# A change to a kernel

A Trainium2 kernel in Tile for eight cores. Each change is traced through the code before it is run; then its result is given, and at the end why.

## The inputs

From the reference program:

~~~python
D_MODEL = 2048
BATCH = 1
SEQ = 256
DEPTH = 1
MIX_W = D_MODEL
DN_HEADS = 8
DN_HEAD_DIM = MIX_W // (2 * DN_HEADS)
DN_W = DN_HEADS * DN_HEAD_DIM
SB_HEADS = 8
SB_HEAD_DIM = MIX_W // (2 * SB_HEADS)
SB_W = SB_HEADS * SB_HEAD_DIM
CONV_K = 4
DN_CHUNK = 64
SB_BLOCK = 128
D_FF = ((8 * D_MODEL // 3 + 255) // 256) * 256
PLE_DIM = 256
RMS_EPS = 1e-6
L2_EPS = 1e-6
IN_SIZES = (DN_W, DN_W, DN_W, DN_W, DN_HEADS, DN_HEADS, SB_W, SB_W, SB_W)
IN_COLS = sum(IN_SIZES)
IN_SPLITS = tuple(int(s) for s in np.cumsum(IN_SIZES)[:-1])
kernel_name = "hybrid_deltanet_stickbreaking_macaron_block"
_drawn_inputs = setup_float32
def setup_float32(seed: int = 0) -> dict:
    key = jax.random.key(0)
    ks = jax.random.split(key, 24)
    f32 = jnp.float32
    nrm = lambda k, shape, fan_in: jax.random.normal(k, shape, f32) * (fan_in ** -0.5)
    gain = lambda k, shape: 1.0 + 0.02 * jax.random.normal(k, shape, f32)
    dt = jnp.exp(jax.random.uniform(ks[20], (DEPTH, DN_HEADS), f32, np.log(1e-3), np.log(1e-1)))
    return {
        "x": jax.random.normal(ks[0], (BATCH, SEQ, D_MODEL), f32),
        "p": jax.random.normal(ks[1], (DEPTH, BATCH, SEQ, PLE_DIM), f32),
        "ffn1_norm": gain(ks[2], (DEPTH, D_MODEL)),
        "ffn1_w_gu": nrm(ks[3], (DEPTH, D_MODEL, 2 * D_FF), D_MODEL),
        "ffn1_w_down": nrm(ks[4], (DEPTH, D_FF, D_MODEL), D_FF),
        "mix_norm": gain(ks[5], (DEPTH, D_MODEL)),
        "w_in": nrm(ks[6], (DEPTH, D_MODEL, IN_COLS), D_MODEL),
        "dn_conv": nrm(ks[7], (DEPTH, CONV_K, 3 * DN_W), CONV_K),
        "dn_a_log": jnp.log(jax.random.uniform(ks[8], (DEPTH, DN_HEADS), f32, 1.0, 16.0)),
        "dn_dt_bias": dt + jnp.log(-jnp.expm1(-dt)),
        "dn_out_norm": gain(ks[9], (DEPTH, DN_HEAD_DIM)),
        "w_out": nrm(ks[10], (DEPTH, MIX_W, D_MODEL), MIX_W),
        "ffn2_norm": gain(ks[11], (DEPTH, D_MODEL)),
        "ffn2_w_gu": nrm(ks[12], (DEPTH, D_MODEL, 2 * D_FF), D_MODEL),
        "ffn2_w_down": nrm(ks[13], (DEPTH, D_FF, D_MODEL), D_FF),
        "ple_norm": gain(ks[14], (DEPTH, D_MODEL)),
        "ple_w_gate": nrm(ks[15], (DEPTH, D_MODEL, D_MODEL), D_MODEL),
        "ple_w_proj": nrm(ks[16], (DEPTH, PLE_DIM, D_MODEL), PLE_DIM),
        "final_norm": gain(ks[17], (D_MODEL,)),
    }
def setup_float32(seed=0):
    import zlib
    import numpy as np
    out = dict(_drawn_inputs(seed))
    spreads = {}
    factors = {'ffn1_norm': 6.215,
     'mix_norm': 3.966,
     'dn_out_norm': 22.244,
     'ffn2_norm': 22.129,
     'ple_norm': 200.0,
     'final_norm': 22.538,
     'ple_w_gate': 30.872,
     'p': 8.0,
     'ple_w_proj': 8.0}
    for name, (base, spread) in spreads.items():
        noise = np.random.default_rng([zlib.crc32(name.encode()), seed]).standard_normal(out[name].shape)
        drawn = base * np.exp(spread * noise) if base else spread * noise
        out[name] = __import__('jax').numpy.asarray(drawn.astype(out[name].dtype))
    for name, factor in factors.items():
        out[name] = (out[name] * factor).astype(out[name].dtype)
    return out
def setup_inputs():
    return {k: jnp.asarray(v).astype(jnp.bfloat16) for k, v in setup_float32(0).items()}
~~~

## The kernel

This version passes the check below.

~~~python
import contextlib
import ml_dtypes
import numpy as np
from concourse import bass, mybir
BF = mybir.dt.bfloat16
HF = mybir.dt.float16
F32 = mybir.dt.float32
OP = mybir.AluOpType
AF = mybir.ActivationFunctionType
ALL8 = ("core_a", "core_b", "hbm")
GROUPS = [list(range(8))]
D = 2048
FF = 704
UO = FF + 64
NEG = -1.0e30
PAY = 129
ASC = 2.0 ** -4
OSC = 2.0 ** -4
FSC = 2.0 ** -8
NSC = (2.0 ** -2, 2.0 ** -6, 2.0 ** -11)
B = {"T4": 4, "RX": 2, "F2": 3, "S1": 5, "SH": 10, "H2": 5, "HH": 26}
def input_shard_spec():
    return {
        "ffn1_w_down": (None, ALL8, None),
        "ffn2_w_down": (None, ALL8, None),
        "mix_norm": (None, ALL8),
        "ffn2_norm": (None, ALL8),
        "ple_norm": (None, ALL8),
        "w_out": (None, None, ALL8),
        "ple_w_gate": (None, None, ALL8),
        "ple_w_proj": (None, None, ALL8),
        "final_norm": (ALL8,),
    }
def _constants():
    i = np.arange(128)
    p, f = i[:, None], i[None, :]
    c = {}
    c["ident"] = (p == f)
    c["triu"] = (p <= f)
    c["ntril"] = -1.0 * (p >= f)
    c["nones"] = -np.ones((128, 128))
    c["negL"] = np.where(p > f, 0.0, NEG)
    c["negU"] = np.where(p < f, 0.0, NEG)
    c["negUi"] = np.where(p <= f, 0.0, NEG)
    c["mU"] = (p < f)
    prev = 1
    for b in (2, 8, 32, 128):
        c["m%d" % b] = -1.0 * (((p // b) == (f // b)) & ((p // prev) != (f // prev)))
        prev = b
    names = list(c)
    return names, np.concatenate([c[n].astype(np.float32) for n in names], axis=1)
class Ev:
    def __init__(self):
        self.t = None
class Order:
    SEM = 0.2
    def __init__(self):
        self.now = self.end = 0.0
        self.free = {}
        self.ready = {}
        self.ev = {}
        self.q = []
        self.hi = False
    def e(self, name):
        return self.ev.setdefault(name, Ev())
    def set(self, name, t=None):
        self.e(name).t = max(self.now, self.end) if t is None else t
    def span(self, eng, dur, at=None):
        t = max(self.now if at is None else at, self.free.get(eng, 0.0)) + dur
        self.free[eng] = t
        return t
    def op(self, eng, fn, args, kw):
        aps = [a for a in (*args, *kw.values()) if hasattr(a, "free_size")]
        if not aps:
            return
        o, reads = aps[0], aps[1:]
        n = 1
        for d in o.shape[1:]:
            n *= d
        if eng == "pe":
            dur = 0.07 * n / 128 * (4 if reads[0].dtype == F32 else 1)
            dur = max(dur, 0.03)
        elif eng == "act":
            dur = 0.1 + 0.00083 * n
        elif eng == "dve":
            slow = fn in ("tensor_tensor", "scalar_tensor_tensor") or any(".PSUM" in str(a.space) or "PS" in str(a.space) for a in reads)
            dur = 0.065 + (0.00105 if slow else 0.00053) * n
        else:
            dur = 0.5
        t0 = self.now
        for a in reads:
            w = self.ready.get(a.tensor.name)
            if w:
                t0 = max(t0, w[0] + (0.0 if w[1] == eng else self.SEM))
        t = self.span(eng, dur, t0)
        for a in [o] + [kw[k] for k in ("accum_out",) if kw.get(k) is not None]:
            self.ready[a.tensor.name] = (t, eng)
        self.end = max(self.end, t)
    def coll(self, rcv, late=0.5):
        go = max(self.now + 0.9, self.free.get("pool", 0.0) + 0.3)
        t = self.span("dma", 1.5, go) + late
        self.free["pool"] = go
        self.ready[rcv.tensor.name if hasattr(rcv, "tensor") else rcv[:].tensor.name] = (t, "pool")
        return t - self.now
    def add(self, gen, late=0.0):
        self.q.append([0.0, late, gen, None])
    def run(self):
        while self.q:
            best = None
            for it in self.q:
                if it[3] is not None:
                    if it[3].t is None:
                        continue
                    it[0] = max(it[0], it[3].t)
                    it[3] = None
                if best is None or it[0] + it[1] < best[0] + best[1]:
                    best = it
            assert best is not None, "stuck"
            self.now = best[0]
            self.end = 0.0
            try:
                y = next(best[2])
            except StopIteration:
                self.q.remove(best)
                continue
            best[0] = max(self.now, self.end)
            if isinstance(y, str):
                best[3] = self.e(y)
            elif y is not None:
                best[0] = max(best[0], self.now + y)
class Eng:
    def __init__(self, order, real, name):
        self._o, self._r, self._n = order, real, name
    def __getattr__(self, fn):
        real = getattr(self._r, fn)
        def call(*a, **k):
            r = real(*a, **k)
            self._o.op(self._n, fn, a, k)
            return r
        return call
def kernel(tc, ins, outs):
    with contextlib.ExitStack() as st:
        _body(tc, ins, outs[0], st)
def _body(tc, ins, out, st):
    nc = tc.nc
    O = Order()
    V, S, G, T = (Eng(O, e, n) for e, n in ((nc.vector, "dve"), (nc.scalar, "act"), (nc.gpsimd, "pool"), (nc.tensor, "pe")))
    names, cdata = _constants()
    cdram = nc.inline_tensor(cdata.astype(ml_dtypes.bfloat16), name="kconst")
    pid = nc.sync.partition_id()
    ppid = nc.gpsimd.partition_id()
    pool = st.enter_context(tc.sbuf_pool(name="sb", bufs=1))
    wk = st.enter_context(tc.sbuf_pool(name="wk", bufs=2))
    pp = st.enter_context(tc.psum_pool(name="ps", bufs=8))
    ET = mybir.EngineType
    st.enter_context(tc.manual_schedule(engines={ET.SP, ET.PE, ET.Activation, ET.DVE}))
    SYNC = mybir.DependencyInfo(mybir.DependencyClass.Sync, mybir.DependencyReason.DATA)
    def psum():
        return pp.tile([128, 512], F32, tag="ps", name="ps")
    def s1(n="s1"):
        return wk.tile([128, 256], F32, tag="S1", bufs=B["S1"], name=n)
    def sh(n="sh", dt=F32):
        return wk.tile([128, 128], dt, tag="SH", bufs=B["SH"], name=n)
    def h2(n="h2"):
        return wk.tile([128, 2, 128], HF, tag="H2", bufs=B["H2"], name=n)
    def hh(n="hh"):
        return wk.tile([128, 128], HF, tag="HH", bufs=B["HH"], name=n)
    def f2(n="f2"):
        return wk.tile([128, 512], F32, tag="F2", bufs=B["F2"], name=n)
    def col(n):
        return wk.tile([128, 1], F32, tag="c_" + n, name=n)
    def flat(ap):
        return ap.rearrange("p c f -> p (c f)")
    S.preload_act_table_set("natural_log_exp_and_others")
    ident_bf = pool.tile([128, 128], BF, name="ident_bf")
    cst = pool.tile([128, len(names) * 128], F32, name="cst")
    x_sb = pool.tile([128, 2, D], BF, tag="X8", name="x_sb")
    xTa = pool.tile([128, 2, 16, 128], HF, tag="XT", name="xTa")
    xs = pool.tile([128, 2, 256], BF, tag="xs", name="xs")
    wi = pool.tile([128, 16, 6, 128], BF, name="wi")
    wv = pool.tile([128, 16, 130], BF, name="wv")
    hT = [pool.tile([128, 2, 128], F32, name="hT%d" % h) for h in range(2)]
    eps6 = pool.tile([128, 1], F32, name="eps6")
    V.memset(eps6[:], 1e-6)
    ones_bf = pool.tile([128, 128], BF, name="ones_bf")
    V.memset(ones_bf[:], 1.0)
    mhalf = pool.tile([128, 1], F32, name="mhalf")
    V.memset(mhalf[:], -0.5)
    n1r = pool.tile([16, 128], BF, name="n1r")
    n1 = pool.tile([128, 16], F32, name="n1")
    rows = pool.tile([32, 128], BF, name="rows")
    V.memset(rows[:], 0.0)
    rowsT = pool.tile([128, 32], F32, name="rowsT")
    hp = pool.tile([128, 2], BF, name="hp")
    wpj = pool.tile([128, 2, 256], BF, name="wpj")
    fbc = pool.tile([128, 256], BF, name="fbc")
    pre = pool.tile([128, 3, 260], HF, name="pre")
    V.memset(pre[:, :, 0:3], 0.0)
    kT = pool.tile([128, 2, 128], HF, name="kT")
    qT = pool.tile([128, 2, 128], HF, name="qT")
    skT = pool.tile([128, 2, 128], HF, name="skT")
    sqT = pool.tile([128, 2, 128], HF, name="sqT")
    sv = pool.tile([128, 2, 128], HF, name="sv")
    state = pool.tile([128, 128], HF, name="state")
    diag = pool.tile([128, 3, 4, 128], BF, name="diag")
    ident_h = pool.tile([128, 128], HF, name="ident_h")
    ident_s = pool.tile([128, 128], HF, name="ident_s")
    nws = pool.tile([128, 3, 2], F32, name="nws")
    hpf = pool.tile([128, 2], F32, name="hpf")
    nA = pool.tile([128, 1], F32, name="nA")
    triuA = pool.tile([128, 128], F32, name="triuA")
    pph = pool.tile([128, 2, 256], F32, name="pph")
    W = {}
    def C(n):
        k = names.index(n)
        return cst[:, k * 128:(k + 1) * 128]
    epsn = {}
    for sc in NSC + (FSC, 1.0):
        t = pool.tile([128, 1], F32, name="epsn%d" % len(epsn))
        V.memset(t[:], 1e-6 * sc * sc)
        epsn[sc] = t
    def rstd_col(src, sc, nm):
        r = col(nm)
        S.activation(r[:], src, AF.Ln, scale=sc * sc / D, bias=epsn[sc][:])
        S.activation(r[:], r[:], AF.Exp, scale=-0.5)
        return r
    def bcast_col(c, nm):
        ps = psum()
        T.matmul(ps[:, 0:128], c.to_broadcast([128, 128]), C("ident"), start=True, stop=True)
        r = sh(nm)
        S.copy(r[:], ps[:, 0:128])
        return r
    hist = []
    def ld(o, i, us, lag=None, ev=None):
        d = nc.sync.dma_start(out=o, in_=i)
        if lag and len(hist) >= lag:
            tc.add_manual_dep(d.ins, hist[-lag][0].ins.name, SYNC, reason="bounded dma queue")
            O.now = max(O.now, hist[-lag][1])
        t = O.span("dma", us, O.now + 1.3) + 1.5
        if us >= 0.5:
            hist.append((d, t))
        if ev:
            O.set(ev, t)
        yield 0.4
    def ldp(o, i):
        nc.gpsimd.dma_start(out=o, in_=i)
        O.span("pool", 1.0)
    xr = ins["x"][0].rearrange("(t p) d -> p t d", p=128)
    win = ins["w_in"][0].rearrange("(a p) n -> p a n", p=128)
    def loads():
        yield from ld(ident_bf[:], cdram[:, 0:128], 0.1)
        yield from ld(x_sb[:, 0], xr[:, 0], 1.6)
        yield from ld(n1r[:], ins["ffn1_norm"][0].rearrange("(a p) -> a p", p=128), 0.1, ev="x0")
        for j, n in enumerate(("mix_norm", "ffn2_norm", "ple_norm")):
            ldp(rows[2 * j:2 * j + 2, :], ins[n][0].rearrange("(c p) -> c p", p=128))
        for c in range(3):
            ldp(rows[6 + 4 * c:10 + 4 * c, :], ins["dn_conv"][0][:, bass.ds(ppid * 128 + c * 1024, 128)])
        ldp(rows[18:19, :], ins["dn_out_norm"][0:1, :])
        ldp(hp[:, 0:1], ins["dn_a_log"][0:1, bass.ds(ppid, 1)].to_broadcast([128, 1]))
        ldp(hp[:, 1:2], ins["dn_dt_bias"][0:1, bass.ds(ppid, 1)].to_broadcast([128, 1]))
        W["gu1"] = []
        wg = ins["ffn1_w_gu"][0].rearrange("(a p) n -> p a n", p=128)
        for i in range(4):
            t = pool.tile([128, 4, UO + FF], BF, tag="w1_%d" % i, name="w1_1_%d" % i)
            W["gu1"].append(t)
            for o in range(2):
                yield from ld(t[:, :, o * UO:o * UO + FF], wg[:, 4 * i:4 * i + 4, bass.ds(pid * FF + o * 8 * FF, FF)], 2.185,
                              ev="gu1_%d" % i if o else None)
            if i == 0:
                yield from ld(x_sb[:, 1], xr[:, 1], 1.6, ev="x1")
        cb = W["cb"] = wk.tile([128, len(names) * 128], BF, tag="T4", bufs=B["T4"], name="cb")
        yield from ld(cb[:], cdram[:], 1.2, ev="cst")
        W["dn1"] = []
        wd = ins["ffn1_w_down"][0]
        for q in range(4):
            t = pool.tile([128, 6, 512], BF, tag="w2_%d" % q, name="w2_1_%d" % q)
            V.memset(t[64:128, 5], 0.0)
            W["dn1"].append(t)
            yield from ld(t[:, 0:5], wd[0:640, q * 512:(q + 1) * 512].rearrange("(a p) n -> p a n", p=128), 1.986)
            yield from ld(t[0:64, 5], wd[640:704, q * 512:(q + 1) * 512], 0.2, ev="dn1_%d" % q)
            if q == 0:
                yield from ld(xs[:], xr[:, :, bass.ds(pid * 256, 256)], 0.4, ev="small")
        offs = [0, 1024, 2048, 3072, 4112, 5136]
        def wib(c):
            for hh in range(4):
                yield from ld(wi[:, 4 * hh:4 * hh + 4, c], win[:, 4 * hh:4 * hh + 4, bass.ds(pid * 128 + offs[c], 128)], 0.728, lag=4,
                              ev="wi%d" % c if hh == 3 else None)
        with nc.allow_non_contiguous_dma(reason="two columns of w_in"):
            yield from ld(wv[:, :, 128:129], win[:, :, bass.ds(pid + 4096, 1)], 0.9, lag=4)
            yield from ld(wv[:, :, 129:130], win[:, :, bass.ds(pid + 4104, 1)], 0.9, lag=4)
        for hh in range(4):
            yield from ld(wv[:, 4 * hh:4 * hh + 4, 0:128], win[:, 4 * hh:4 * hh + 4, bass.ds(pid * 128 + 6160, 128)], 0.728, lag=4,
                          ev="wv" if hh == 3 else None)
        yield from wib(1)
        yield from wib(0)
        for c in (2, 3, 5, 4):
            yield from wib(c)
        yield "gu1done"
        wo = W["wo"] = pool.tile([128, 16, 256], BF, tag="XT", name="wo")
        for hh in range(4):
            yield from ld(wo[:, 4 * hh:4 * hh + 4], ins["w_out"][0].rearrange("(a p) n -> p a n", p=128)[:, 4 * hh:4 * hh + 4], 0.8, lag=4,
                          ev="wo" if hh == 3 else None)
        wg = ins["ffn2_w_gu"][0].rearrange("(a p) n -> p a n", p=128)
        W["gu2"] = []
        for i in range(4):
            t = pool.tile([128, 4, UO + FF], BF, tag="w1_%d" % i, name="w1_2_%d" % i)
            W["gu2"].append(t)
            for o in range(2):
                for hh in range(4):
                    yield from ld(t[:, hh, o * UO:o * UO + FF], wg[:, 4 * i + hh, bass.ds(pid * FF + o * 8 * FF, FF)], 0.55, lag=4,
                                  ev="gu2_%d" % i if o and hh == 3 else None)
        yield "res"
        p_sb = W["p_sb"] = pool.tile([128, 2, 256], BF, tag="xs", name="p_sb")
        yield from ld(p_sb[:], ins["p"][0, 0].rearrange("(t p) d -> p t d", p=128), 0.4)
        yield from ld(wpj[:], ins["ple_w_proj"][0].rearrange("(a p) n -> p a n", p=128), 0.4)
        yield from ld(fbc[:], ins["final_norm"][:].rearrange("(o n) -> o n", o=1).to_broadcast([128, 256]), 0.2, ev="wp")
        yield "dn1done"
        W["dn2"] = []
        wd = ins["ffn2_w_down"][0]
        for q in range(4):
            t = pool.tile([128, 6, 512], BF, tag="w2_%d" % q, name="w2_2_%d" % q)
            V.memset(t[64:128, 5], 0.0)
            W["dn2"].append(t)
            yield from ld(t[:, 0:2], wd[0:256, q * 512:(q + 1) * 512].rearrange("(a p) n -> p a n", p=128), 0.8, lag=4)
            yield from ld(t[:, 2:5], wd[256:640, q * 512:(q + 1) * 512].rearrange("(a p) n -> p a n", p=128), 1.2, lag=4)
            yield from ld(t[0:64, 5], wd[640:704, q * 512:(q + 1) * 512], 0.2, ev="dn2_%d" % q)
        wgt = W["wgt"] = pool.tile([128, 16, 256], BF, tag="X8", name="wgt")
        for hh in range(8):
            yield from ld(wgt[:, 2 * hh:2 * hh + 2], ins["ple_w_gate"][0].rearrange("(a p) n -> p a n", p=128)[:, 2 * hh:2 * hh + 2], 0.5,
                          lag=4, ev="wgt" if hh == 7 else None)
    def misc():
        yield "cst"
        V.tensor_copy(cst[:], W["cb"][:])
        V.tensor_copy(ident_h[:], ident_bf[:])
        V.tensor_scalar(ident_s[:], ident_bf[:], 1.0 / ASC, None, OP.mult)
        O.set("cst_ok")
        yield "small"
        ps = psum()
        pb = ps[:].bitcast(BF)
        T.transpose(pb[:, 0:32], rows[:], ident_bf[0:32, 0:32])
        for h in range(2):
            for c in range(2):
                T.transpose(pb[:, 128 + h * 256 + c * 128:256 + h * 256 + c * 128], xs[:, h, c * 128:(c + 1) * 128], ident_bf[:])
        V.tensor_copy(rowsT[:], pb[:, 0:32])
        for h in range(2):
            V.tensor_copy(flat(hT[h][:]), pb[:, 128 + h * 256:384 + h * 256])
        O.set("res")
        for j in range(3):
            V.tensor_scalar(nws[:, j], rowsT[:, 2 * j:2 * j + 2], NSC[j], None, OP.mult)
        for c in range(3):
            for k in range(4):
                V.tensor_scalar(diag[:, c, k], ident_bf[:], rowsT[:, 6 + 4 * c + k:7 + 4 * c + k], None, OP.mult)
        V.tensor_copy(hpf[:], hp[:])
        yield "lnexp"
        S.activation(nA[:], hpf[:, 0:1], AF.Exp)
        V.tensor_scalar(triuA[:], C("triu"), nA[:], -1.0, OP.mult, OP.mult)
        yield "gu2a"
        pT = wk.tile([128, 2, 256], BF, tag="S1", bufs=B["S1"], name="pT")
        ps = psum()
        pb = ps[:].bitcast(BF)
        for t in range(2):
            for a in range(2):
                T.transpose(pb[:, (a * 2 + t) * 128:(a * 2 + t + 1) * 128], W["p_sb"][:, t, a * 128:(a + 1) * 128], ident_bf[:])
        V.tensor_copy(flat(pT[:]), pb[:, 0:512])
        ps = psum()
        for t in range(2):
            for a in range(2):
                T.matmul(ps[:, t * 256:(t + 1) * 256], pT[:, a, t * 128:(t + 1) * 128], wpj[:, a], start=a == 0, stop=a == 1)
        V.tensor_scalar(flat(pph[:]), ps[:], 0.5, None, OP.mult)
    def ffn_banks():
        return [psum() for _ in range(3)]
    def ffn_k(banks, w, k, rhs):
        tg = lambda f: banks[0][:, f * 128:(f + 1) * 128] if f < 4 else banks[1][:, 0:128]
        tu = lambda f: banks[2][:, f * 128:(f + 1) * 128] if f < 4 else banks[1][:, 128:256]
        wt, kk = w[k // 4], k % 4
        a, z = k == 0, k == 15
        kw = dict(stop=z, skip_group_check=True)
        for f in range(5):
            if f == 3:
                yield
            T.matmul(tg(f), wt[:, kk, f * 128:(f + 1) * 128], rhs, start=a and f in (0, 4), **kw)
            T.matmul(tu(f), wt[:, kk, UO + f * 128:UO + (f + 1) * 128], rhs, start=a and f == 0, **kw)
        T.matmul(banks[1][:, 256:384], wt[:, kk, 640:768], rhs, start=False, **kw)
    def ffn_act(banks, rbc, silu):
        act = wk.tile([128, 6, 128], HF, tag="act", name="act")
        V.memset(act[64:128, 5], 0.0)
        pieces = [(banks[0][:, 0:512], banks[2][:, 0:512], 0, 128, 0, 4),
                  (banks[1][:, 0:128], banks[1][:, 128:256], 0, 128, 4, 5),
                  (banks[1][0:64, 256:384], banks[1][64:128, 256:384], 64, 64, 5, 6)]
        r3 = lambda ap: ap.rearrange("p (a f) -> p a f", f=128)
        hold = []
        for pg, pu, ub, n_, f0, f1 in pieces:
            n = (f1 - f0) * 128
            bc = lambda b0, n_=n_, m=f1 - f0: rbc[b0:b0 + n_, :].unsqueeze(1).to_broadcast([n_, m, 128])
            mk = f2 if n == 512 else sh
            g, u, s = [mk(x)[0:n_, 0:n] for x in ("fg", "fu", "fs")]
            V.tensor_tensor(r3(g), r3(pg), bc(0), OP.mult)
            if silu:
                S.activation(s, g, AF.Silu)
            else:
                V.tensor_scalar(g, g, -40.0, None, OP.max)
                S.activation(s, g, AF.Exp, scale=-1.0)
            hold.append((g, u, s, pu, bc(ub), n_, f0, f1))
        yield
        for g, u, s, pu, b_, n_, f0, f1 in hold:
            V.scalar_tensor_tensor(r3(u), r3(pu), 0.5 * ASC, b_, OP.mult, OP.mult)
            if not silu:
                V.tensor_tensor(u, u, g, OP.mult)
                S.activation(s, s, AF.Ln, bias=1.0)
                S.activation(s, s, AF.Exp, scale=-1.0)
        yield
        for g, u, s, pu, b_, n_, f0, f1 in hold:
            V.tensor_tensor(flat(act[0:n_, f0:f1]), u, s, OP.mult)
        yield
        return act
    def ffn_down(which, act, h):
        snd = wk.tile([128, 16, 128], HF, tag="T4", bufs=B["T4"], name="snd")
        for q in range(4):
            yield "dn%d_%d" % (which, q)
            ps = psum()
            wt = W["dn%d" % which][q]
            for m in range(4):
                for f in range(6):
                    T.matmul(ps[:, m * 128:(m + 1) * 128], wt[:, f, m * 128:(m + 1) * 128], act[:, f, :], start=f == 0, stop=f == 5)
                yield
            dst = flat(snd[:, q * 4:(q + 1) * 4])
            (V.tensor_copy if q % 2 == 0 else S.copy)(dst, ps[:])
        return snd
    def exch_rs(snd, h, nm):
        rcv = wk.tile([128, 8, 2, 128], HF, tag="RX", bufs=B["RX"], name="rsr" + nm)
        with tc.collective(replica_groups=GROUPS, shared_outs=[rcv[:]], sems=1, stream="r%d" % h) as cc:
            cc.remote_dma_broadcast_einops(rcv[:], snd[:].rearrange("p (s c) f -> p s c f", c=2), remote_sem=cc.sems[0],
                                           rearrange="R p S c f -> S p R c f")
            cc.wait_inc(cc.sems[0], 16, acquire=[rcv[:]])
        yield O.coll(rcv, 0.5 + h)
        ps = psum()
        for r in range(8):
            T.matmul(ps[:, 0:256], ident_s[:], flat(rcv[:, r]), start=r == 0, stop=r == 7)
        yield
        V.tensor_tensor(flat(hT[h][:]), ps[:, 0:256], flat(hT[h][:]), OP.add)
    def exch_ag(h, j, nm):
        pay = wk.tile([128, PAY], F32, tag="pay", name="pay" + nm)
        sq = wk.tile([128, 256], BF, tag="H2", bufs=B["H2"], name="hsq")
        S.activation(sq[:], flat(hT[h][:]), AF.Square)
        V.tensor_tensor(pay[:, 0:128].bitcast(HF).rearrange("p (c f) -> p c f", c=2), hT[h][:],
                        nws[:, j].unsqueeze(2).to_broadcast([128, 2, 128]), OP.mult)
        yield
        ps = psum()
        for c in range(2):
            T.matmul(ps[:, 0:1], sq[:, c * 128:(c + 1) * 128], ones_bf[:, 0:1], start=c == 0, stop=c == 1)
        yield
        V.tensor_copy(pay[:, 128:129], ps[:, 0:1])
        rcv = wk.tile([128, 8, PAY], F32, tag="agr", name="agr" + nm)
        with tc.collective(replica_groups=GROUPS, shared_outs=[rcv[:]], sems=1, stream="g%d" % h) as cc:
            cc.remote_dma_broadcast_einops(rcv[:], pay[:], remote_sem=cc.sems[0], repeat="R p f -> S p R f")
            cc.wait_inc(cc.sems[0], 16, acquire=[rcv[:]])
        O.set("ag_" + nm, O.now)
        yield O.coll(rcv, 0.5 + h)
        return rcv
    def rstd_of(rcv, sc, pw=False):
        ss = col("nss")
        V.reduce_sum(ss[:], rcv[:, :, 128:129], axis=mybir.AxisListType.XY)
        if pw:
            r = col("nr")
            V.tensor_scalar(ss[:], ss[:], sc * sc / D, 1e-6 * sc * sc, OP.mult, OP.add)
            G.tensor_tensor(r[:], ss[:], mhalf[:], OP.pow)
            return r
        return rstd_col(ss[:], sc, "nr")
    def rhs_ag(rcv):
        return lambda k: rcv[:, k // 2, (k % 2) * 64:(k % 2) * 64 + 64].bitcast(HF)
    R = {}
    def ffn1(h):
        yield "x%d" % h
        if h == 0:
            ps = psum()
            pb = ps[:].bitcast(BF)
            T.transpose(pb[:, 0:16], n1r[:], ident_bf[0:16, 0:16])
            V.tensor_copy(n1[:], pb[:, 0:16])
        for b in range(2):
            ps = psum()
            pb = ps[:].bitcast(BF)
            for a in range(8):
                k = b * 8 + a
                T.transpose(pb[:, a * 128:(a + 1) * 128], x_sb[:, h, k * 128:(k + 1) * 128], ident_bf[:])
            yield
            V.tensor_tensor(xTa[:, h, b * 8:(b + 1) * 8], pb.rearrange("p (a f) -> p a f", f=128),
                            n1[:, b * 8:(b + 1) * 8].unsqueeze(2).to_broadcast([128, 8, 128]), OP.mult)
        sq = wk.tile([128, D], BF, tag="T4", bufs=B["T4"], name="xsq")
        ss = col("xss")
        S.activation(sq[:], x_sb[:, h], AF.Square, accum_out=ss[:])
        r = rstd_col(ss[:], 1.0, "xr")
        banks = ffn_banks()
        for i in range(4):
            yield "gu1_%d" % i
            if h == 0:
                V.tensor_copy(W["gu1"][i][:, :, FF:UO], W["gu1"][i][:, :, UO + 640:UO + 704])
            if h == 1:
                yield "g1a_%d" % i
            for k in range(4 * i, 4 * i + 4):
                while h == 1 and O.hi:
                    yield 0.3
                O.hi = h == 0
                yield from ffn_k(banks, W["gu1"], k, xTa[:, h, k])
                yield
            O.hi = False
            if h == 0:
                O.set("g1a_%d" % i)
        if h == 1:
            O.set("gu1done")
        yield "cst_ok"
        rbc = bcast_col(r[:], "rbc1")
        if h == 0:
            S.preload_act_table_set("silu_and_others")
        act = yield from ffn_act(banks, rbc, True)
        if h == 1:
            S.preload_act_table_set("natural_log_exp_and_others")
            O.set("lnexp")
        yield "gu1done" if h == 0 else "down0"
        snd = yield from ffn_down(1, act, h)
        O.set("down%d" % h)
        if h == 1:
            O.set("dn1done")
        yield "res" if h == 0 else "ag_a0"
        yield from exch_rs(snd, h, "a%d" % h)
        R["m", h] = yield from exch_ag(h, 0, "a%d" % h)
        O.set("m%d" % h)
    M = {}
    def blk(rhs, ps, off, c):
        for k in range(16):
            T.matmul(ps[:, off:off + 128], wi[:, k, c], rhs(k), start=k == 0, stop=k == 15)
            if k % 4 == 3:
                yield
    def inproj(h):
        yield "m%d" % h
        if h == 1:
            yield "ip0"
        rcv = R["m", h]
        rhs = rhs_ag(rcv)
        rc = rstd_of(rcv, NSC[0])
        nrc = M["nrc", h] = col("nrc")
        V.tensor_scalar(nrc[:], rc[:], -1.0, None, OP.mult)
        M["rc", h] = rc
        yield "wv"
        psV = M["psV", h] = psum()
        for k in range(16):
            T.matmul(psV[:, 0:130], rhs(k), wv[:, k], start=k == 0, stop=k == 15)
            if k % 4 == 3:
                yield
        M["rbc", h] = bcast_col(rc[:], "rbcm")
        O.set("ab%d" % h)
        yield "wi1"
        psA = M["psA", h] = psum()
        yield from blk(rhs, psA, 0, 1)
        O.set("k%d" % h)
    def inproj2(h):
        yield "k%d" % h
        rhs = rhs_ag(R["m", h])
        psB = M["psB", h] = psum()
        for c, off in ((0, 0), (2, 128), (3, 256)):
            yield "wi%d" % c
            yield from blk(rhs, psB, off, c)
        O.set("qvz%d" % h)
        pss = M["pss", h] = psum()
        for c, off in ((5, 128), (4, 0)):
            yield "wi%d" % c
            yield from blk(rhs, pss, off, c)
        O.set("sb%d" % h)
        O.set("ip%d" % h)
    def sigmoid(y, x):
        S.activation(y, x, AF.Exp, scale=-1.0)
        S.activation(y, y, AF.Ln, bias=1.0)
        S.activation(y, y, AF.Exp, scale=-1.0)
    def gates(h):
        yield "ab%d" % h
        psV, rc, nrc = M["psV", h], M["rc", h], M["nrc", h]
        ea = wk.tile([128, 2], F32, tag="ea", name="ea")
        x1 = col("x1")
        V.scalar_tensor_tensor(x1[:], psV[:, 128:129], rc[:], hpf[:, 1:2], OP.mult, OP.add)
        V.scalar_tensor_tensor(ea[:, 0:1], x1[:], -1.0, x1[:], OP.mult, OP.min)
        V.tensor_scalar(ea[:, 1:2], psV[:, 129:130], nrc[:], 40.0, OP.mult, OP.min)
        yield
        S.activation(ea[:], ea[:], AF.Exp)
        S.activation(ea[:], ea[:], AF.Ln, bias=1.0)
        yield
        gl = col("gl")
        V.scalar_tensor_tensor(gl[:], x1[:], 0.0, ea[:, 0:1], OP.max, OP.add)
        nlb = col("nlb")
        V.tensor_scalar(nlb[:], ea[:, 1:2], -1.0, None, OP.mult)
        beta = M["beta", h] = col("beta")
        S.activation(beta[:], ea[:, 1:2], AF.Exp, scale=-1.0)
        S.activation(sv[:, h], psV[:, 0:128], AF.Copy, scale=rc[:])
        yield
        psg = M["psg", h] = psum()
        T.matmul(psg[:, 256:257], triuA[:], gl[:], start=True, stop=True)
        T.matmul(psg[:, 0:128], gl[:].to_broadcast([128, 128]), triuA[:], start=True, stop=False)
        T.matmul(psg[:, 0:128], nlb[:].to_broadcast([128, 128]), C("ident"), start=False, stop=True)
        T.matmul(psg[:, 128:256], gl[:].to_broadcast([128, 128]), triuA[:], start=True, stop=True)
        yield
        gneg = col("gneg")
        V.tensor_scalar(gneg[:], psg[:, 256:257], -1.0, None, OP.mult)
        dd = M["dd", h] = wk.tile([128, 3, 128], F32, tag="dd", name="dd")
        kn = names.index("negU")
        V.tensor_tensor(flat(dd[:, 1:3]), psg[:, 0:256], cst[:, kn * 128:(kn + 2) * 128], OP.add)
        gbc = col("gbc")
        V.tensor_tensor(gbc[:], psg[:, 256:257], nlb[:], OP.add)
        V.scalar_tensor_tensor(dd[:, 0], psg[:, 128:256], -1.0, C("negL"), OP.mult, OP.add)
        if h == 0:
            gl_ = col("glast")
            V.tensor_copy(gl_[:], psg[:, 255:256])
        else:
            nb = M["nb"] = col("nb")
            V.tensor_scalar(nb[:], beta[:], -1.0, None, OP.mult)
        yield
        S.activation(dd[:, 1:3], dd[:, 1:3], AF.Exp, bias=gneg[:])
        S.activation(dd[:, 0], dd[:, 0], AF.Exp, bias=gbc[:])
        if h == 0:
            el = M["el"] = col("el")
            S.activation(el[:], gneg[:], AF.Exp, bias=gl_[:])
        else:
            eg = M["eg"] = col("eg")
            S.activation(eg[:], psg[:, 256:257], AF.Exp)
            qe = M["qe"] = sh("qe")
            S.activation(qe[:], psg[:, 128:256], AF.Exp)
        yield
        dmU = M["dmU", h] = wk.tile([128, 4, 128], HF, tag="dmU", name="dmU")
        km = names.index("m2")
        for a in (0, 2):
            V.tensor_tensor(dmU[:, a:a + 2], dd[:, 1].unsqueeze(1).to_broadcast([128, 2, 128]),
                            cst[:, (km + a) * 128:(km + a + 2) * 128].rearrange("p (a f) -> p a f", a=2), OP.mult)
            if a == 0:
                dmL = M["dmL", h] = sh("dmL")
                V.tensor_tensor(dmL[:], dd[:, 0], C("m2"), OP.mult)
        O.set("gates%d" % h)
    def vz(h):
        yield "qvz%d" % h
        psB, rbc = M["psB", h], M["rbc", h]
        for c, o in ((0, 0), (2, 128)):
            V.tensor_tensor(pre[:, c, 3 + h * 128:131 + h * 128], psB[:, o:o + 128], rbc[:], OP.mult)
        zz = sh("zz")
        V.tensor_tensor(zz[:], psB[:, 256:384], rbc[:], OP.mult)
        yield
        psc = psum()
        for c, o in ((0, 0), (2, 128)):
            for k in range(4):
                T.matmul(psc[:, o:o + 128], diag[:, c, k], pre[:, c, h * 128 + k:h * 128 + k + 128], start=k == 0, stop=k == 3)
        yield
        xc = f2("xcv")
        V.tensor_scalar(xc[:, 0:256], psc[:, 0:256], -40.0, None, OP.max)
        V.tensor_scalar(xc[:, 256:384], zz[:], -40.0, None, OP.max)
        yield
        y = f2("yv")
        sigmoid(y[:, 0:384], xc[:, 0:384])
        yield
        yq = sh("yq")
        yv = hh("yvs")
        V.tensor_tensor(yv[:], y[:, 128:256], xc[:, 128:256], OP.mult)
        V.tensor_tensor(yq[:], y[:, 0:128], xc[:, 0:128], OP.mult)
        sq2 = wk.tile([128, 128], BF, tag="HH", bufs=B["HH"], name="sqq")
        V.tensor_tensor(sq2[:], yq[:], yq[:], OP.mult)
        yield
        pst = psum()
        ptb = pst[:].bitcast(HF)
        T.transpose(ptb[:, 0:128], yv[:], ident_h[:])
        psn = psum()
        T.matmul(psn[:, 0:128], ones_bf[:], sq2[:], start=True, stop=True)
        yield
        rn = sh("rnq")
        S.activation(rn[:], psn[:, 0:128], AF.Ln, bias=eps6[:])
        S.activation(rn[:], rn[:], AF.Exp, scale=-0.5)
        yield
        V.scalar_tensor_tensor(qT[:, h], yq[:], 128.0 ** -0.5, rn[:], OP.mult, OP.mult)
        psQ = psum()
        T.matmul(psQ[:, 0:128], kT[:, h], qT[:, h], start=True, stop=True)
        zs = M["zs", h] = sh("zs")
        V.scalar_tensor_tensor(zs[:], xc[:, 256:384], rowsT[:, 18:19], y[:, 256:384], OP.mult, OP.mult)
        yield "gates%d" % h
        vt = M["vt", h] = hh("vt") if h == 0 else sh("vt")
        if h == 0:
            S.activation(vt[:], ptb[:, 0:128], AF.Copy, scale=M["beta", h][:])
        else:
            S.copy(vt[:], ptb[:, 0:128])
        at = M["at", h] = hh("at")
        V.tensor_tensor(at[:], psQ[:, 0:128], M["dd", h][:, 2], OP.mult)
        if h == 1:
            qeb = M["qeb"] = hh("qeb")
            V.tensor_tensor(qeb[:], M["qe"][:], qT[:, 1], OP.mult)
        O.set("vt%d" % h)
    def dn(h):
        yield "k%d" % h
        psA, rbc = M["psA", h], M["rbc", h]
        V.tensor_tensor(pre[:, 1, 3 + h * 128:131 + h * 128], psA[:, 0:128], rbc[:], OP.mult)
        yield
        psc = psum()
        for k in range(4):
            T.matmul(psc[:, 0:128], diag[:, 1, k], pre[:, 1, h * 128 + k:h * 128 + k + 128], start=k == 0, stop=k == 3)
        yield
        xc = sh("xc")
        V.tensor_scalar(xc[:], psc[:, 0:128], -40.0, None, OP.max)
        yield
        y = sh("y")
        sigmoid(y[:], xc[:])
        yield
        ys = hh("ys")
        V.tensor_tensor(ys[:], y[:], xc[:], OP.mult)
        sq2 = wk.tile([128, 128], BF, tag="HH", bufs=B["HH"], name="sqk")
        V.tensor_tensor(sq2[:], ys[:], ys[:], OP.mult)
        yield
        psn = psum()
        T.matmul(psn[:, 0:128], ones_bf[:], sq2[:], start=True, stop=True)
        yield
        rn = sh("rn")
        S.activation(rn[:], psn[:, 0:128], AF.Ln, bias=eps6[:])
        S.activation(rn[:], rn[:], AF.Exp, scale=-0.5)
        yield
        V.tensor_tensor(kT[:, h], ys[:], rn[:], OP.mult)
        yield
        psG = psum()
        T.matmul(psG[:, 0:128], kT[:, h], kT[:, h], start=True, stop=True)
        O.set("kT%d" % h)
        yield "gates%d" % h
        dmU = M["dmU", h]
        LU = wk.tile([128, 4, 128], HF, tag="LU", name="LU")
        P0 = hh("P0")
        V.tensor_tensor(P0[:], psG[:, 0:128], M["dmL", h][:], OP.mult)
        V.tensor_tensor(LU[:, 0:2], psG[:, 0:128].unsqueeze(1).to_broadcast([128, 2, 128]), dmU[:, 0:2], OP.mult)
        Tm = hh("T")
        V.tensor_tensor(Tm[:], P0[:], ident_h[:], OP.add)
        Sm = hh("S")
        V.tensor_tensor(Sm[:], LU[:, 0], ident_h[:], OP.add)
        yield
        for l in range(1, 4):
            last = l == 3
            Lt = LU[:, l]
            pe_, pet = psum(), psum()
            T.matmul(pet[:, 0:128], Tm[:], Lt, start=True, stop=True)
            T.matmul(pe_[:, 0:128], Lt, Tm[:], start=True, stop=True)
            yield
            E, ET_ = hh("E"), hh("ET")
            S.copy(ET_[:], pet[:, 0:128])
            V.tensor_copy(E[:], pe_[:, 0:128])
            if l == 1:
                V.tensor_tensor(LU[:, 2:4], psG[:, 0:128].unsqueeze(1).to_broadcast([128, 2, 128]), dmU[:, 2:4], OP.mult)
            yield
            pxt, pf = psum(), psum()
            T.matmul(pxt[:, 0:128], E[:], Sm[:], start=True, stop=True)
            T.matmul(pf[:, 0:128], ET_[:], E[:], start=True, stop=True)
            if not last:
                px = psum()
                T.matmul(px[:, 0:128], Sm[:], E[:], start=True, stop=True)
            yield
            F, XT, X = hh("F"), hh("XT"), hh("X")
            S.copy(F[:], pf[:, 0:128])
            V.tensor_tensor(XT[:], pxt[:, 0:128], Sm[:], OP.add)
            if not last:
                V.tensor_tensor(X[:], px[:, 0:128], Tm[:], OP.add)
            yield
            if not last:
                p3 = psum()
                T.matmul(p3[:, 0:128], XT[:], F[:], start=True, stop=True)
            p4 = psum()
            T.matmul(p4[:, 0:128], F[:], XT[:], start=True, stop=True)
            yield
            if not last:
                Tm = hh("T")
                V.tensor_tensor(Tm[:], p3[:, 0:128], X[:], OP.add)
            Sm = hh("S")
            V.tensor_tensor(Sm[:], p4[:, 0:128], XT[:], OP.add)
            yield
        yield "vt%d" % h
        vt = M["vt", h]
        if h == 0:
            Rr = vt
            pk = psum()
            pkb = pk[:].bitcast(HF)
            T.transpose(pkb[:, 0:128], kT[:, 0], ident_h[:])
            ktm = hh("ktm")
            S.copy(ktm[:], pkb[:, 0:128])
        else:
            yield "state"
            psk = psum()
            T.matmul(psk[:, 0:128], kT[:, 1], state[:], start=True, stop=True)
            qeb = M["qeb"]
            r0 = sh("r0")
            V.scalar_tensor_tensor(r0[:], psk[:, 0:128], M["eg"][:], vt[:], OP.mult, OP.subtract)
            Rr = hh("R")
            V.tensor_scalar(Rr[:], r0[:], M["nb"][:], None, OP.mult)
            yield
        psv2 = psum()
        T.matmul(psv2[:, 0:128], Sm[:], Rr[:], start=True, stop=True)
        pso = psum()
        if h == 1:
            T.matmul(pso[:, 0:128], state[:], qeb[:], start=True, stop=False)
        yield
        vn = hh("vn")
        V.tensor_copy(vn[:], psv2[:, 0:128])
        yield
        T.matmul(pso[:, 0:128], vn[:], M["at", h][:], start=h == 0, stop=True)
        if h == 0:
            vs = hh("vs")
            S.activation(vs[:], psv2[:, 0:128], AF.Copy, scale=M["el"][:])
        yield
        osq = wk.tile([128, 128], BF, tag="HH", bufs=B["HH"], name="osq")
        S.activation(osq[:], pso[:, 0:128], AF.Square)
        if h == 0:
            psS = psum()
            T.matmul(psS[:, 0:128], ktm[:], vs[:], start=True, stop=True)
            S.copy(state[:], psS[:, 0:128])
            O.set("state")
        yield
        psr = psum()
        T.matmul(psr[:, 0:128], ones_bf[:], osq[:], start=True, stop=True)
        yield
        ro = sh("ro")
        S.activation(ro[:], psr[:, 0:128], AF.Ln, scale=1.0 / 128, bias=eps6[:])
        S.activation(ro[:], ro[:], AF.Exp, scale=-0.5)
        yield
        yield "sbdone%d" % h
        V.scalar_tensor_tensor(ro[:], ro[:], OSC, M["zs", h][:], OP.mult, OP.mult)
        V.tensor_tensor(M["opay", h][:, 0], pso[:, 0:128], ro[:], OP.mult)
        yield
        orc = wk.tile([128, 8, 2, 128], HF, tag="RX", bufs=B["RX"], name="orc%d" % h)
        with tc.collective(replica_groups=GROUPS, shared_outs=[orc[:]], sems=1, stream="r%d" % h) as cc:
            cc.remote_dma_broadcast_einops(orc[:], M["opay", h][:], remote_sem=cc.sems[0], repeat="R p c f -> S p R c f")
            cc.wait_inc(cc.sems[0], 16, acquire=[orc[:]])
        yield O.coll(orc, 0.5 + h)
        yield "wo"
        psw = psum()
        wo = W["wo"]
        for m in range(2):
            yield
            for k in range(16):
                T.matmul(psw[:, m * 128:(m + 1) * 128], wo[:, k, m * 128:(m + 1) * 128], orc[:, k % 8, k // 8], start=k == 0, stop=k == 15)
        yield
        V.scalar_tensor_tensor(flat(hT[h][:]), psw[:, 0:256], 1.0 / OSC, flat(hT[h][:]), OP.mult, OP.add)
        R["f", h] = yield from exch_ag(h, 1, "b%d" % h)
        O.set("f%d" % h)
    def sb(h):
        yield "sb%d" % h
        pss, rbc = M["pss", h], M["rbc", h]
        V.tensor_tensor(skT[:, h], pss[:, 128:256], rbc[:], OP.mult)
        V.scalar_tensor_tensor(sqT[:, h], pss[:, 0:128], 128.0 ** -0.5, rbc[:], OP.mult, OP.mult)
        opay = M["opay", h] = wk.tile([128, 2, 128], HF, tag="opay", name="opay")
        yield
        nb_ = h + 1
        n = nb_ * 128
        psz = psum()
        for b in range(nb_):
            T.matmul(psz[:, b * 128:(b + 1) * 128], skT[:, b], sqT[:, h], start=b == 0, stop=False, skip_group_check=True)
        yield
        az = s1("az")
        S.activation(az[:, 0:n], psz[:, 0:n], AF.Abs)
        S.activation(az[:, 0:n], az[:, 0:n], AF.Exp, scale=-1.0)
        yield
        S.activation(az[:, 0:n], az[:, 0:n], AF.Ln, bias=1.0)
        yield
        sp = s1("sp")
        V.scalar_tensor_tensor(sp[:, 0:n], psz[:, 0:n], 0.0, az[:, 0:n], OP.max, OP.add)
        V.tensor_tensor(sp[:, n - 128:n], sp[:, n - 128:n], C("mU"), OP.mult)
        yield
        for b in range(nb_):
            T.matmul(psz[:, b * 128:(b + 1) * 128], C("ntril"), sp[:, b * 128:(b + 1) * 128], start=False, stop=True, skip_group_check=True)
            if b < nb_ - 1:
                T.matmul(psz[:, b * 128:(b + 1) * 128], C("nones"), sp[:, n - 128:n], start=False, stop=True, skip_group_check=True)
        yield
        la = s1("la")
        V.scalar_tensor_tensor(la[:, n - 128:n], psz[:, n - 128:n], 0.0, C("negU"), OP.min, OP.add)
        if nb_ == 2:
            V.tensor_scalar(la[:, 0:128], psz[:, 0:128], 0.0, None, OP.min)
        yield
        aT = wk.tile([128, 256], HF, tag="H2", bufs=B["H2"], name="aT")
        S.activation(aT[:, 0:n], la[:, 0:n], AF.Exp)
        yield
        psa = psum()
        for b in range(nb_):
            T.matmul(psa[:, 0:128], sv[:, b], aT[:, b * 128:(b + 1) * 128], start=b == 0, stop=b == nb_ - 1)
        yield
        S.activation(opay[:, 1], psa[:, 0:128], AF.Copy, scale=OSC)
        O.set("sbdone%d" % h)
    def ffn2(h):
        yield "f%d" % h
        if h == 1:
            yield "gu2a"
        rcv = R["f", h]
        rc = rstd_of(rcv, NSC[1])
        rhs = rhs_ag(rcv)
        banks = ffn_banks()
        for k in range(16):
            if k % 4 == 0:
                yield "gu2_%d" % (k // 4)
                if h == 0:
                    wt = W["gu2"][k // 4]
                    V.tensor_copy(wt[:, :, FF:UO], wt[:, :, UO + 640:UO + 704])
            yield from ffn_k(banks, W["gu2"], k, rhs(k))
            yield
            if k == 3:
                rbc = bcast_col(rc[:], "rbc2")
        O.set("gu2a" if h == 0 else "gu2b")
        act = yield from ffn_act(banks, rbc, False)
        if h == 1:
            S.preload_act_table_set("silu_and_others")
        yield "gu2b" if h == 0 else "down2_0"
        snd = yield from ffn_down(2, act, h)
        O.set("down2_%d" % h)
        yield from exch_rs(snd, h, "c%d" % h)
        R["p", h] = yield from exch_ag(h, 2, "c%d" % h)
        pst = psum()
        for c in range(2):
            T.transpose(pst[:, c * 128:(c + 1) * 128], hT[h][:, c], C("ident"))
        htm = s1("htm")
        V.tensor_copy(htm[:], pst[:, 0:256])
        rcv = R["p", h]
        rc = rstd_of(rcv, NSC[2], True)
        V.tensor_scalar(rc[:], rc[:], 0.5, None, OP.mult)
        rhs = rhs_ag(rcv)
        yield "wgt"
        psz = psum()
        for k in range(16):
            T.matmul(psz[:, 0:256], rhs(k), W["wgt"][:, k], start=k == 0, stop=k == 15)
        yield
        th = s1("th")
        S.activation(th[:], psz[:, 0:256], AF.Tanh, scale=rc[:])
        yield
        V.scalar_tensor_tensor(th[:], th[:], 1.0, pph[:, h], OP.add, OP.mult)
        V.tensor_tensor(htm[:], htm[:], th[:], OP.add)
        yield
        pay = wk.tile([128, PAY], F32, tag="pay", name="payf%d" % h)
        sq = s1("hsqf")
        ssf = col("ssf")
        S.activation(sq[:], htm[:], AF.Square, accum_out=ssf[:])
        V.scalar_tensor_tensor(pay[:, 0:128].bitcast(HF), htm[:], FSC, fbc[:], OP.mult, OP.mult)
        V.tensor_copy(pay[:, 128:129], ssf[:])
        yield
        rcv = wk.tile([128, 8, PAY], F32, tag="agr", name="agrf%d" % h)
        with tc.collective(replica_groups=GROUPS, shared_outs=[rcv[:]], sems=1, stream="g%d" % h) as cc:
            cc.remote_dma_broadcast_einops(rcv[:], pay[:], remote_sem=cc.sems[0], repeat="R p f -> S p R f")
            cc.wait_inc(cc.sems[0], 16, acquire=[rcv[:]])
        yield O.coll(rcv, 0.5 + h)
        rf = rstd_of(rcv, FSC, True)
        ob = wk.tile([128, 8, 256], BF, tag="T4", bufs=B["T4"], name="ob")
        V.tensor_scalar(ob[:], rcv[:, :, 0:128].bitcast(HF), rf[:], None, OP.mult)
        nc.sync.dma_start(out=out[0, h * 128:(h + 1) * 128, :], in_=ob[:].rearrange("p r f -> p (r f)"))
    O.add(loads())
    for g, late in ((ffn1, 0.0), (gates, 0.0), (inproj, 0.0), (dn, 0.0), (inproj2, 0.25), (vz, 0.15), (sb, 0.2), (ffn2, 0.5)):
        O.add(g(0), late)
    for g, late in ((ffn1, 0.0), (gates, 0.3), (inproj, 0.35), (dn, 0.3), (inproj2, 0.5), (vz, 0.4), (sb, 0.4), (ffn2, 0.5)):
        O.add(g(1), late)
    O.add(misc(), 0.6)
    O.run()
~~~

## The check

Each version is built for the chip and then run in the instruction-level simulator with its race detector on. The run must end, and the outputs must be finite and agree with the reference within bounds. A version can fail by a data race, a semaphore race, a deadlock, NaN or inf, wrong values, a read of memory that it has not written, or a refusal by the build. The simulator fills memory that was never written with NaN and refuses most reads of bytes that still belong to an earlier tile. Tile gives a tile its slot at its first write; tiles of one tag take their slots in the order in which the code first writes them, while other ready work may be reordered; a deadlock over slots is found when the kernel is built.

## Change 1, to the kernel above

~~~diff
--- before.py
+++ after.py
@@ -18,7 +18,7 @@
 OSC = 2.0 ** -4
 FSC = 2.0 ** -8
 NSC = (2.0 ** -2, 2.0 ** -6, 2.0 ** -11)
-B = {"T4": 4, "RX": 2, "F2": 3, "S1": 5, "SH": 10, "H2": 5, "HH": 26}
+B = {"T4": 4, "RX": 2, "F2": 4, "S1": 4, "SH": 10, "H2": 5, "HH": 26}
 def input_shard_spec():
     return {
         "ffn1_w_down": (None, ALL8, None),
@@ -231,13 +231,13 @@
         S.copy(r[:], ps[:, 0:128])
         return r
     hist = []
-    def ld(o, i, us, lag=None, ev=None):
+    def ld(o, i, us, lag=None, ev=None, bound=False):
         d = nc.sync.dma_start(out=o, in_=i)
         if lag and len(hist) >= lag:
             tc.add_manual_dep(d.ins, hist[-lag][0].ins.name, SYNC, reason="bounded dma queue")
             O.now = max(O.now, hist[-lag][1])
         t = O.span("dma", us, O.now + 1.3) + 1.5
-        if us >= 0.5:
+        if us >= 0.5 or bound:
             hist.append((d, t))
         if ev:
             O.set(ev, t)
@@ -263,11 +263,15 @@
         for i in range(4):
             t = pool.tile([128, 4, UO + FF], BF, tag="w1_%d" % i, name="w1_1_%d" % i)
             W["gu1"].append(t)
-            for o in range(2):
-                yield from ld(t[:, :, o * UO:o * UO + FF], wg[:, 4 * i:4 * i + 4, bass.ds(pid * FF + o * 8 * FF, FF)], 2.185,
-                              ev="gu1_%d" % i if o else None)
-            if i == 0:
-                yield from ld(x_sb[:, 1], xr[:, 1], 1.6, ev="x1")
+            for a in ((0, 1, 4) if i == 0 else (0, 2, 4) if i == 1 else (0, 4),):
+                for lo, hi in zip(a, a[1:]):
+                    for o in range(2):
+                        yield from ld(t[:, lo:hi, o * UO:o * UO + FF], wg[:, 4 * i + lo:4 * i + hi, bass.ds(pid * FF + o * 8 * FF, FF)],
+                                      0.546 * (hi - lo), ev="gu1_%d" % (4 * i + lo) if o else None)
+                    if i == 0 and lo == 0:
+                        yield from ld(x_sb[:, 1], xr[:, 1], 1.6, ev="x1")
+                    for k in range(4 * i + lo + 1, 4 * i + hi):
+                        O.set("gu1_%d" % k, O.e("gu1_%d" % (4 * i + lo)).t)
         cb = W["cb"] = wk.tile([128, len(names) * 128], BF, tag="T4", bufs=B["T4"], name="cb")
         yield from ld(cb[:], cdram[:], 1.2, ev="cst")
         W["dn1"] = []
@@ -307,7 +311,7 @@
             W["gu2"].append(t)
             for o in range(2):
                 for hh in range(4):
-                    yield from ld(t[:, hh, o * UO:o * UO + FF], wg[:, 4 * i + hh, bass.ds(pid * FF + o * 8 * FF, FF)], 0.55, lag=4,
+                    yield from ld(t[:, hh, o * UO:o * UO + FF], wg[:, 4 * i + hh, bass.ds(pid * FF + o * 8 * FF, FF)], 0.55, lag=3,
                                   ev="gu2_%d" % i if o and hh == 3 else None)
         yield "res"
         p_sb = W["p_sb"] = pool.tile([128, 2, 256], BF, tag="xs", name="p_sb")
@@ -321,8 +325,8 @@
             t = pool.tile([128, 6, 512], BF, tag="w2_%d" % q, name="w2_2_%d" % q)
             V.memset(t[64:128, 5], 0.0)
             W["dn2"].append(t)
-            yield from ld(t[:, 0:2], wd[0:256, q * 512:(q + 1) * 512].rearrange("(a p) n -> p a n", p=128), 0.8, lag=4)
-            yield from ld(t[:, 2:5], wd[256:640, q * 512:(q + 1) * 512].rearrange("(a p) n -> p a n", p=128), 1.2, lag=4)
+            for a in range(5):
+                yield from ld(t[:, a], wd[a * 128:(a + 1) * 128, q * 512:(q + 1) * 512], 0.4, lag=4, bound=True)
             yield from ld(t[0:64, 5], wd[640:704, q * 512:(q + 1) * 512], 0.2, ev="dn2_%d" % q)
         wgt = W["wgt"] = pool.tile([128, 16, 256], BF, tag="X8", name="wgt")
         for hh in range(8):
@@ -393,7 +397,8 @@
             n = (f1 - f0) * 128
             bc = lambda b0, n_=n_, m=f1 - f0: rbc[b0:b0 + n_, :].unsqueeze(1).to_broadcast([n_, m, 128])
             mk = f2 if n == 512 else sh
-            g, u, s = [mk(x)[0:n_, 0:n] for x in ("fg", "fu", "fs")]
+            g, u = [mk(x)[0:n_, 0:n] for x in ("fg", "fu")]
+            s = g if silu else mk("fs")[0:n_, 0:n]
             V.tensor_tensor(r3(g), r3(pg), bc(0), OP.mult)
             if silu:
                 S.activation(s, g, AF.Silu)
@@ -455,7 +460,7 @@
             cc.remote_dma_broadcast_einops(rcv[:], pay[:], remote_sem=cc.sems[0], repeat="R p f -> S p R f")
             cc.wait_inc(cc.sems[0], 16, acquire=[rcv[:]])
         O.set("ag_" + nm, O.now)
-        yield O.coll(rcv, 0.5 + h)
+        yield O.coll(rcv, 0.5 + h if j != 1 else 1.3)
         return rcv
     def rstd_of(rcv, sc, pw=False):
         ss = col("nss")
@@ -490,21 +495,20 @@
         S.activation(sq[:], x_sb[:, h], AF.Square, accum_out=ss[:])
         r = rstd_col(ss[:], 1.0, "xr")
         banks = ffn_banks()
-        for i in range(4):
-            yield "gu1_%d" % i
+        for k in range(16):
             if h == 0:
-                V.tensor_copy(W["gu1"][i][:, :, FF:UO], W["gu1"][i][:, :, UO + 640:UO + 704])
-            if h == 1:
-                yield "g1a_%d" % i
-            for k in range(4 * i, 4 * i + 4):
-                while h == 1 and O.hi:
+                yield "gu1_%d" % k
+                wt = W["gu1"][k // 4]
+                V.tensor_copy(wt[:, k % 4, FF:UO], wt[:, k % 4, UO + 640:UO + 704])
+            else:
+                yield "g1a_%d" % k
+                while O.hi:
                     yield 0.3
-                O.hi = h == 0
-                yield from ffn_k(banks, W["gu1"], k, xTa[:, h, k])
-                yield
+            O.hi = h == 0
+            yield from ffn_k(banks, W["gu1"], k, xTa[:, h, k])
             O.hi = False
             if h == 0:
-                O.set("g1a_%d" % i)
+                O.set("g1a_%d" % k)
         if h == 1:
             O.set("gu1done")
         yield "cst_ok"
@@ -942,7 +946,7 @@
     O.add(loads())
     for g, late in ((ffn1, 0.0), (gates, 0.0), (inproj, 0.0), (dn, 0.0), (inproj2, 0.25), (vz, 0.15), (sb, 0.2), (ffn2, 0.5)):
         O.add(g(0), late)
-    for g, late in ((ffn1, 0.0), (gates, 0.3), (inproj, 0.35), (dn, 0.3), (inproj2, 0.5), (vz, 0.4), (sb, 0.4), (ffn2, 0.5)):
+    for g, late in ((ffn1, 0.0), (gates, 0.3), (inproj, 0.35), (dn, 0.3), (inproj2, 2.0), (vz, 0.8), (sb, 0.8), (ffn2, 0.5)):
         O.add(g(1), late)
     O.add(misc(), 0.6)
     O.run()
~~~

### Trace

**Step 1. The hunks in order.**
- `B`: F2 goes from 3 to 4 slots of 2048 bytes, S1 from 5 to 4 slots of 1024 bytes.
- `ld`: new argument `bound`, so a short DMA can enter `hist`.
- `loads`, gu1: tiles `w1_0` and `w1_1` are filled in parts, with events `gu1_0` to `gu1_15`.
- `loads`, gu2: `lag=4` becomes 3.
- `loads`, dn2: two DMAs per quarter become five of one row block each.
- `ffn_act`: with `silu`, `s` is `g`.
- `exch_ag`: the modelled delay for `j == 1` becomes 1.3.
- `ffn1`: one loop over 16 k, the pad copy per k, events `g1a_k`.
- Lateness of `inproj2(1)`, `vz(1)`, `sb(1)`: 2.0, 0.8, 0.8.

**Step 2. Does the extra KiB fit?** Bytes per partition, small tiles rounded to 32.
- Pool `sb`, large tiles: cst 6144, X8 8192, XT 8192, xs 1024, wi 24576, wv 4160, w1 4 x 11776 = 47104, w2 4 x 6144 = 24576. That is 123968.
- Pool `sb`, rest: hT 2048, diag 3072, pph 2048, wpj 1024, fbc 512, pre 1568, the five head tiles 2560, and ident_bf, ones_bf, n1r, rows, state at 256 each (1280). Also ident_h and ident_s 512, triuA 512, n1 64, rowsT 128, eleven tiny tiles 352. That is 15680; pool total 139648.
- Pool `wk`: T4 16384, RX 8192, F2 8192, S1 4096, SH 5120, H2 2560, HH 6656, act 3072, pay 1088, agr 8256, dd 3072, dmU 2048, LU 2048, opay 1024, sixteen column tags 1024, ea 64. That is 72896.

The sum is 212544. The Trainium skill's SBUF page gives 224 KiB less 16 KiB of descriptor scratch, about 208 KiB. About 300 bytes remain, so it fits on the printed tiles; any hidden allocation by the builder is not visible. With S1 left at 5 it would not fit.

**Step 3. gu1 parts.** The outer `for a in (... ,):` is a one-element tuple, the conditional binding tighter than the comma. For i=0, a=(0,1,4): pairs (0,1), (1,4). For i=1: (0,2), (2,4). For i=3: (0,4). Each pair issues o=0 to columns 0..703 and o=1 to columns 768..1471, with source rows `4*i+lo:4*i+hi` of equal shape. Every k is covered once. `gu1_{4i+lo}` is set by `ld` at o=1 before its yield, so `O.e(...).t` is a number when the following k copy it. At i=1: `gu1_4`, then 5, then `gu1_6`, then 7. At i=3: `gu1_12`, then 13 to 15. All sixteen waits are met, and `x1` is still set after the first pair.

**Step 4. Who writes the pad before it is read?** `ffn_k` reads `wt[:, kk, 640:768]`; columns 704..767 come from `V.tensor_copy(wt[:, k % 4, FF:UO], wt[:, k % 4, UO + 640:UO + 704])`, 64 columns from 1408..1471, which the o=1 DMA wrote. For k=0 it precedes `ffn_k` in the h=0 branch; likewise k=7 and k=15. Half 1 stands behind `g1a_k`, set only after half 0 has issued that k. The code thus issues writer before reader, and Tile draws the waits from the accesses. A later DMA into another row block of the same tile at worst waits for earlier accesses. No cycle.

**Step 5. `O.hi` and PSUM flags.** For h=0, `O.hi` is true only inside `ffn_k`, which yields plainly and always resumes, so half 1's `while O.hi` ends. Half 1 may clear the flag early; that changes priority alone. The halves own separate banks, k=0 is first and k=15 last in each, so `start=a` still clears each bank once at the head of its group: banks 0 and 1 by `tg`, bank 2 by `tu`. Six banks, one for `bcast_col` and one for `misc` make eight.

**Step 6. Does in-place Silu lose a value?** With `silu`, `S.activation(s, g, AF.Silu)` writes the same elements it reads. The only later reader is `V.tensor_tensor(flat(act...), u, s, OP.mult)`, wanting the Silu result; `u` gets `g` only under `if not silu`. In `ffn2` a separate `fs` still exists. The values stand.

**Step 7. F2 slots.** A silu activation now holds g and u, a `vz` holds xc and y, an `ffn2` activation holds three. Two silu halves: 4. Two `vz`: 4. `vz(1)` with `ffn2(0)` would be 5. By the modelled loads, `wi` ends near 55 us and gu2 near 76, and `vz(1)` needs only `wi`, while the activation needs all four gu2 tiles. Two microseconds of lateness do not bridge that. `ffn2(1)` has its 16 matmul rounds after `gu2a`, longer than the first activation. No excess.

**Step 8. S1 with four.** In `sb`, az and sp are live together; la is written after sp's last matmul in code. Two halves give at most 4. `pT` is written and consumed in `misc` without a yield; at that late point `sb` is over. In `ffn2`, htm lives with th, then with hsqf, th being read before hsqf is written: two per half, four for both. Were slots strictly cyclic, lockstep halves could make hsqf want htm's slot; slots come from a free pool, and the halves are separated by their exchanges.

**Step 9. dn2 and lag.** `t[:, a]` gets rows a*128 to a*128+127: a=0 gives 0..127, a=4 gives 512..639, and `t[0:64, 5]` keeps 640..703. This matches the old `(a p) n -> p a n`. Shapes are [128,512] on both sides. `bound=True` appends all five. Each manual edge points to an earlier DMA on the same issuing queue, -3 or -4 entries back, so it cannot close a cycle. As an edge a smaller lag only adds waiting; through `O.now` in `ld` it also moves the modelled times, and with them the generated order.

**Step 10. `exch_ag`.** `0.5 + h if j != 1 else 1.3` parses as intended; it feeds the model only. Real completion is still `cc.wait_inc(cc.sems[0], 16, ...)`, on the same stream and in the same program for all cores.

**Step 11. Could the new lateness exhaust PSUM, SH or agr?** Delaying `inproj2(1)` moves first writes of psB1 and pss1 later, away from half 0's peak. It holds rbcm1, dmL1, qe and psV1's consumers no longer than `dn(1)`, which waits on `vt1` anyway. SH gains relief in the silu `ffn_act` from six to four; in `ffn2` it stays at six. `agr` for b0 needs a0, whose readers in `inproj2(0)` precede `dn(0)`'s exchange through `vt0` and `sbdone0`; b1 needs a1 likewise. The exact peak of eight PSUM slots and ten SH slots depends on the generated order and is not fully countable here; no concrete overrun appears.

**Step 12. Weighing.** No wrong index, unordered access or unwritten read was found. What remains is a slot deadlock from the new order, then the margin of about 300 bytes. The riskiest new access is the per-k pad read, closed by the `V.tensor_copy` before `ffn_k` and by `yield "g1a_%d" % k`. The forecast is a pass.

Verdict before the run: it passes the check (chance of passing: 80 in 100).

### Result

The version passed the check.

## Why change 1 passed

A near version deadlocked:

~~~text
concourse.bass_interp.DeadlockException: Deadlock detected!
Tile fu_703 (needed by I-724, InstTensorScalarPtr from kernel.py::137) is waiting for a slot of tag 'F2' of pool 'wk' (bufs=3); all of that tag's slots are held by fs_665, fs_704, fu_664.
Tile w2_2_0_1673 (needed by I-1675, InstDMACopy from kernel.py::235) is waiting for a slot of tag 'w2_0' of pool 'sb' (bufs=1); all of that tag's slots are held by w2_1_0_212.
If the tiles on a line above must be live at the same time, raise bufs= for their tag or give some of them another tag.
[cut]
~~~

From that version to this one:

~~~diff
--- before.py
+++ after.py
@@ -19,5 +19,5 @@
 FSC = 2.0 ** -8
 NSC = (2.0 ** -2, 2.0 ** -6, 2.0 ** -11)
-B = {"T4": 4, "RX": 2, "F2": 3, "S1": 5, "SH": 10, "H2": 5, "HH": 26}
+B = {"T4": 4, "RX": 2, "F2": 4, "S1": 4, "SH": 10, "H2": 5, "HH": 26}
 def input_shard_spec():
     return {
@@ -398,5 +398,6 @@
             bc = lambda b0, n_=n_, m=f1 - f0: rbc[b0:b0 + n_, :].unsqueeze(1).to_broadcast([n_, m, 128])
             mk = f2 if n == 512 else sh
-            g, u, s = [mk(x)[0:n_, 0:n] for x in ("fg", "fu", "fs")]
+            g, u = [mk(x)[0:n_, 0:n] for x in ("fg", "fu")]
+            s = g if silu else mk("fs")[0:n_, 0:n]
             V.tensor_tensor(r3(g), r3(pg), bc(0), OP.mult)
             if silu:
~~~

The place that could most easily break is tag F2 while both `ffn1` halves are in `ffn_act`. With the wait on `"g1a_%d" % k`, half 1 can follow half 0 by as little as one k, where the passing kernel's wait per group of four kept it further behind. The two activations therefore overlap.

In the near version each half had wide `fg`, `fu` and `fs` over three slots. The message shows `fu_703` waiting while `fs_665`, `fs_704` and `fu_664` hold all three. By the numbering, likely half 0 holds `fu_664` and `fs_665`, and half 1 holds `fs_704`. Half 0's pair is freed only by `V.tensor_tensor(flat(act[0:n_, f0:f1]), u, s, OP.mult)`. DVE is in `manual_schedule`, so half 1's write of `fu_703` likely stands ahead of that multiply in DVE order: a cycle. The `w2_2_0` line is likely downstream of it.

Here `s = g if silu` leaves two wide tiles per half, and `"F2": 4` holds both pairs, 2 x 2 = 4. The in-place Silu is sound because the silu path never reads the raw gate again. `"S1": 4` pays for part of the extra slot: the listed tiles total 212544 of about 212,800 bytes, and a fifth S1 slot would give 213568. Whether either F2 edit alone suffices is not run. The rule comes from the message and the check's text.

On a chip. No chip run of this version is shown, and a pass in the simulator leaves that open.

The trace in hindsight. Step 7 decided it: "Two silu halves: 4" against four slots, with step 6 closing the in-place Silu and step 2 the space. It did not say that a fixed DVE order turns a shortage into a deadlock.

Step 7 is false in "gu2 near 76", 21 us after its figure for `wi`. It ignored the bounded queue. With `lag=3`, three are in flight and each round costs 1.3 + 0.55 + 1.5 = 3.35 us in the model, so 32 transfers take about 35.7 us, after the `wo` loads. Its "`wi` ends near 55 us" is low for the same reason: with `lag=4` four transfers cost 1.3 + 0.728 + 1.5 = 3.528 us, so the 24 `wi` transfers take about 21.2 us instead of 17.5. The modelled gap is still wider than 21 us, so its conclusion stands.

Step 11 left the PSUM and SH peaks uncounted, and step 8 rested on `sb` being over "at that late point". The pass settles that this build meets no slot deadlock and fits SBUF.

To carry over. When a change brings two halves closer together under a fixed engine order, add up the tiles of each shared tag that both halves hold until their last read, and compare the sum with `bufs`.
